# A change to a kernel

A Trainium2 kernel in raw Bass. Each change is traced through the code before it is run; then its result is given, and at the end why.

## The inputs

From the reference program:

~~~python
D_MODEL = 1024
BATCH = 1
SEQ = 128
DEPTH = 2
DEC_BATCH = 1
DEC_SEQ = 1024
PAST_LEN = 256
GRID_W = 64
N_EVEN = (DEPTH + 1) // 2
N_ODD = DEPTH // 2
MOD_CHUNKS = 6
EPS = 1e-6
CONV_DIM = D_MODEL // 2
CONV_W = 3
N_Q_HEADS = 8
N_KV_HEADS = 2
GQA_GROUP = N_Q_HEADS // N_KV_HEADS
HEAD_DIM = (D_MODEL // 2) // N_Q_HEADS
WINDOW = 128
ATTN_BLOCK = 128
ROPE_BASE = 10000.0
AB_IN = 3 * CONV_DIM + (N_Q_HEADS + 2 * N_KV_HEADS) * HEAD_DIM
AB_OUT = CONV_DIM + N_Q_HEADS * HEAD_DIM
GLA_HEADS = 4
GLA_DK = (D_MODEL // 2) // GLA_HEADS
GLA_DV = D_MODEL // GLA_HEADS
GLA_RANK = 16
GLA_GATE_NORM = 16.0
GLA_CHUNK = 64
GLA_IN = 2 * GLA_HEADS * GLA_DK + 2 * GLA_HEADS * GLA_DV + 2 * GLA_RANK
D_FF = 4 * D_MODEL
NEG_INF = -1e30
kernel_name = 'hybrid_diffusion_conv_swa_gla_step'
_drawn_inputs = setup_inputs
def setup_inputs(seed: int = 0) -> dict:
    key = jax.random.key(seed)
    ks = jax.random.split(key, 24)
    f32 = jnp.float32
    def nrm(k, shape, s):
        return jax.random.normal(k, shape, f32) * s
    return {
        'x_prompt': nrm(ks[0], (BATCH, SEQ, D_MODEL), 1.0),
        'x_sample': nrm(ks[1], (DEC_BATCH, DEC_SEQ, D_MODEL), 1.0),
        'cache_k': nrm(ks[2], (DEC_BATCH, N_EVEN, PAST_LEN, N_KV_HEADS, HEAD_DIM), 1.0),
        'cache_v': nrm(ks[3], (DEC_BATCH, N_EVEN, PAST_LEN, N_KV_HEADS, HEAD_DIM), 1.0),
        'state_fwd': nrm(ks[4], (DEC_BATCH, N_ODD, GLA_HEADS, GLA_DK, GLA_DV), 0.5),
        'state_bwd': nrm(ks[5], (DEC_BATCH, N_ODD, GLA_HEADS, GLA_DK, GLA_DV), 0.5),
        'c': nrm(ks[6], (DEC_BATCH, D_MODEL), 1.0),
        'c_ctx': nrm(ks[7], (D_MODEL,), 1.0),
        'mod_w': nrm(ks[8], (DEPTH, D_MODEL, MOD_CHUNKS * D_MODEL), D_MODEL ** -0.5),
        'mod_b': nrm(ks[9], (DEPTH, MOD_CHUNKS * D_MODEL), 0.02),
        'norm_g': 1.0 + nrm(ks[10], (DEPTH, 4, D_MODEL), 0.05),
        'ab_w_in': nrm(ks[11], (N_EVEN, D_MODEL, AB_IN), D_MODEL ** -0.5),
        'conv_w': nrm(ks[12], (N_EVEN, CONV_W, CONV_DIM), CONV_W ** -0.5),
        'attn_sink': nrm(ks[13], (N_EVEN, N_Q_HEADS), 1.0),
        'ab_w_out': nrm(ks[14], (N_EVEN, AB_OUT, D_MODEL), AB_OUT ** -0.5),
        'gla_w_in': nrm(ks[15], (N_ODD, D_MODEL, GLA_IN), D_MODEL ** -0.5),
        'gla_gate_w': nrm(ks[16], (N_ODD, 2, GLA_RANK, GLA_HEADS * GLA_DK), GLA_RANK ** -0.5),
        'gla_gate_b': nrm(ks[17], (N_ODD, 2, GLA_HEADS * GLA_DK), 0.1),
        'gla_norm_g': 1.0 + nrm(ks[18], (N_ODD, GLA_DV), 0.05),
        'gla_w_out': nrm(ks[19], (N_ODD, GLA_HEADS * GLA_DV, D_MODEL), (GLA_HEADS * GLA_DV) ** -0.5),
        'mlp_w1': nrm(ks[20], (DEPTH, D_MODEL, D_FF), D_MODEL ** -0.5),
        'mlp_w2': nrm(ks[21], (DEPTH, D_FF, D_MODEL), D_FF ** -0.5),
    }
def setup_inputs(seed=0):
    import zlib
    import numpy as np
    out = dict(_drawn_inputs(seed))
    spreads = {}
    factors = {'cache_k': 3.552,
     'cache_v': 3.131,
     'state_fwd': 25.86,
     'state_bwd': 29.274,
     'attn_sink': 8.0,
     'gla_norm_g': 8.595}
    for name, (base, spread) in spreads.items():
        noise = np.random.default_rng([zlib.crc32(name.encode()), seed]).standard_normal(out[name].shape)
        drawn = base * np.exp(spread * noise) if base else spread * noise
        out[name] = __import__('jax').numpy.asarray(drawn.astype(out[name].dtype))
    for name, factor in factors.items():
        out[name] = (out[name] * factor).astype(out[name].dtype)
    return out
~~~

## The kernel

This version passes the check below. Parts that the changes do not touch are left out, as marked.

~~~python
from contextlib import ExitStack, contextmanager
import numpy as np
import concourse.bass as bass
from concourse import mybir
ALU = mybir.AluOpType
ACT = mybir.ActivationFunctionType
F32 = mybir.dt.float32
F32R = mybir.dt.float32r
U8 = mybir.dt.uint8
AX_X = mybir.AxisListType.X
P = 128
D = 1024
DC = D // P
TILES = 9
TOK = TILES * P
GROUPS = 3
GT = TILES // GROUPS
GN = GT * P
# ... lines 19 to 28 left out
GH = 4
# ... lines 30 to 33 left out
LEVELS = [64, 32, 16, 8, 4, 2, 1]
SLOTS = 4
# ... lines 36 to 42 left out
    def last(self, sem, lag=0):
        v = self.n.get(sem.name, 0) - lag
        if self.i is not None and self.per.get(sem.name, 0):
            v = self.i * self.per[sem.name] + v
        return v
# ... lines 48 to 50 left out
    add = next
# ... lines 52 to 54 left out
        before = dict(self.n)
# ... lines 56 to 63 left out
def build(nc, io):
    base = 16512
    Q = TILES * D * 4
    RA, RB, RC, RD = (base + i * Q for i in range(4))
    RW = base + 4 * Q
    PANEL = D * 4
    RS = RW + 3 * SLOTS * PANEL
    RK = RS + 9248
    def at(name, shape, dt, offset):
        return nc.alloc_sbuf_tensor_at(name, shape, dt, offset=offset)
# ... lines 74 to 113 left out
    gk = at("gk", [P, TILES, GH, P], F32, RD + Q // 2)
    gv = at("gv", [P, TILES, D], F32, RB)
    bc_f = at("bc_f", [P, TILES, GH, P], F32, RA)
    bc_b = at("bc_b", [P, TILES, GH, P], F32, RC)
# ... lines 118 to 125 left out
    TAIL = 2 * HG
# ... lines 127 to 134 left out
    gate1 = [at("gate10", [P, 2, D], F32, RA + TAIL), at("gate11", [P, 2, D], F32, RC)]
# ... lines 136 to 142 left out
    xn = at("xn", [P, GT, D], F32, RW + 8 * PANEL)
    t_g = at("t_g", [P, D], F32, RW + 11 * PANEL)
    raw = at("raw", [P, SLOTS, DC, P], F32, RW)
    w_hi = at("w_hi", [P, SLOTS, DC, P], F32R, RW + SLOTS * PANEL)
    w_lo = at("w_lo", [P, SLOTS, DC, P], F32R, RW + 2 * SLOTS * PANEL)
    w = RW
# ... lines 149 to 165 stand in the diff
    tot_b = at("tot_b", [P, TILES, GH], F32, RS + 8704)
    dec = at("dec", [P, 2 * TILES, GH], F32, RS + 8864)
    rs4 = at("rs4", [P, TILES, 2, GH], F32, RK + 6304)
# ... lines 169 to 186 left out
    with ExitStack() as ctx:
        ps = ctx.enter_context(nc.psum_tensor("ps", [P, 8, 512], F32))
        psf = ps[:, :, :].rearrange("p b n -> p (b n)")
        def sem(name):
            return ctx.enter_context(nc.semaphore(name))
# ... lines 192 to 211 left out
        act_own = sem("act_own")
# ... lines 213 to 229 left out
        pan_used = sem("pan_used")
# ... lines 231 to 270 left out
        gla_in = sem("gla_in")
# ... lines 272 to 274 left out
        g_ln = sem("g_ln")
        g_neg = sem("g_neg")
        g_sum = sem("g_sum")
        d_ready = sem("d_ready")
        e_ready = sem("e_ready")
        xt_ready = sem("xt_ready")
        gram_ready = sem("gram_ready")
        gram_taken = sem("gram_taken")
# ... lines 283 to 288 left out
        st_ready = sem("st_ready")
# ... lines 290 to 295 left out
        ot_ready = sem("ot_ready")
        gm_hi = sem("gm_hi")
        gm_lo = sem("gm_lo")
        dec_ready = sem("dec_ready")
        gla_free = sem("gla_free")
# ... lines 301 to 303 left out
        def attention_steps():
            out = []
            for b in range(TILES):
                if b == 0:
                    tiles = [("own", 0)]
                else:
                    tiles = [("ctx", 0), ("ctx", 1)] + [("own", t) for t in (b - 1, b, b + 1) if 1 <= t < TILES]
                out += [(b, j, u, tiles) for j in range(4) for u in range(2)]
            return out
        def s_bank(step):
            return psf[:, (3 + 2 * (step % 2)) * 512:(5 + 2 * (step % 2)) * 512]
        O_BANK, MOD_BANK = 2, 7
        LATE = 2 * KINDS * DC - 2 * DC
        def half_panel(w, k):
# ... lines 318 to 323 stand in the diff
        def flat(w):
            return w[:, :, :].rearrange("p c n -> p (c n)")
# ... lines 326 to 328 left out
        def _(sp):
            T = Tally()
            def small(dst, src):
                sp.dma_start(dst, src).then_inc(const_in, 16)
# ... lines 333 to 345 left out
            with T.loop(sp, 2, [(acc_free[b], 1) for b in range(4)]) as i:
                for b in range(4):
                    sp.wait_ge(acc_free[b], T.next(acc_free[b]))
                    sp.sem_inc(sp_gate, 1)
                    sp.dma_start(mod_w[b][:], rows[i, b]).then_inc(mod_landed[b], 16)
            def panel(slot, pieces):
                sp.wait_ge(panel_split, T.next(panel_split))
                sp.sem_inc(sp_gate, 1)
                for dst, src in pieces:
                    sp.dma_start(dst, src).then_inc(raw_landed[slot], 16)
# ... lines 356 to 371 left out
            def feed(pieces):
                s = fed[0] % SLOTS
                fed[0] += 1
                sp.wait_ge(pan_used, T.next(pan_used))
                sp.sem_inc(sp_gate, 1)
                for lo, up, c0, c1, src in pieces:
                    dst = p_raw[s][lo:up, c0:c1] if c1 == DC else p_raw[s][lo:up, :, 0:2 * RANK]
                    sp.dma_start(dst, src).then_inc(pan_in[s], 16)
            def out_rows(layer, c):
                if layer:
                    src = io["gla_w_out"][0][P * c:P * (c + 1), :]
                elif c < CC:
                    src = io["ab_w_out"][0][P * c:P * (c + 1), :]
                else:
                    for u in range(2):
                        r = CONV + 4 * HD * u + HD * (c - CC)
                        yield HD * u, HD * (u + 1), 0, DC, io["ab_w_out"][0][r:r + HD, :].rearrange("p (c n) -> p c n", n=P)
                    return
                yield 0, P, 0, DC, src.rearrange("p (c n) -> p c n", n=P)
# ... lines 391 to 405 left out
            def load_x(layer, n):
                if layer == 0:
                    if n == 0:
                        sp.dma_start(xt[0][:, 0, :], io["x_prompt"][0]).then_inc(x_loaded[0], 16)
                        sp.dma_start(xt[0][:, 1:3, :], io["x_sample"][0, 0:2 * P].rearrange("(t p) d -> p t d", p=P)).then_inc(
# ... lines 411 to 414 left out
                else:
                    sp.dma_start(xt[1][:, 3 * n:3 * n + 3, :], x_d[3 * n:3 * n + 3].rearrange("t p d -> p t d")).then_inc(
                        x_loaded[n], 16)
            def out_panels(layer, first):
                for p in range(first, OP_PANELS):
                    feed(out_rows(layer, p % DC))
                    if p in (3, 5, 7):
                        load_x(layer, (p - 3) // 2)
# ... lines 423 to 443 left out
            feed([(0, P, 0, 1, gla[:, GLA_IN - 2 * RANK:].rearrange("(k p) n -> p k n", p=P))])
            for f in range(8):
                feed([(0, P, 0, DC, columns(gla[:, 0:3 * D], f))])
            for g in range(GROUPS):
                for part in range(1, 3):
# ... lines 449 to 455 stand in the diff
                sp.dma_start(io["y_sample"][0, P * (t - 1):P * t], xt[1][:, t, :]).then_inc(y_last, 16)
            sp.wait_ge(y_last, 48)
        TURNS = [0] + list(range(TILES - 1, 0, -1))
        NL = len(LEVELS)
# ... lines 460 to 468 left out
                        out.append(("S", tile, level))
# ... lines 470 to 476 left out
        FACTORS = len(factor_at)
# ... lines 478 to 493 left out
        def factor(m):
            return ps[:, E_BANK[m % 2], :].rearrange("p (h n) -> p h n", h=GH)
        def by_parity(m, s):
            return m[:, :, :].rearrange("p (m s) n -> p m s n", s=2)[:, :, s, :]
        def turned_o(s):
            return psf[:, 512:3 * 512].rearrange("p (m s n) -> p m s n", s=2, n=P)[:, :, s, :]
        def pool_gla(pool):
            pool.wait_ge(g_sum, 2 * GH)
            pool.wait_ge(acc_done[GT - 1], ACC_AFTER_GLA_IN)
            gaps = gap_order()
            for r, (kind, tile, level) in enumerate(gaps):
# ... lines 505 to 507 left out
                if kind in ("k0", "q1"):
                    b = bc_b if kind == "q1" else bc_f
                    ref = tot_b[:, tile].unsqueeze(2) if kind == "q1" else b[:, tile, :, P - 1:P]
                    nc.gpsimd.tensor_tensor(out[:], b[:, tile], ref.broadcast_to([P, GH, P]), ALU.subtract).then_inc(d_ready, 1)
                    continue
                n = LEVELS[level]
                if n == 1:
                    f, b, x = halves(bc_f[:, tile], level), halves(bc_b[:, tile], level), halves(out[:], level)
                    nc.gpsimd.tensor_tensor(x[:, :, 0, :], b[:, :, 0, :], b[:, :, 1, :], ALU.subtract)
                    nc.gpsimd.tensor_tensor(x[:, :, 1, :], f[:, :, 1, :], f[:, :, 0, :], ALU.subtract).then_inc(d_ready, 1)
# ... lines 518 to 520 left out
                nc.gpsimd.tensor_tensor(out[:, :, :].rearrange("p h (b m) -> p (h b) m", m=2 * n), v, ref.broadcast_to(v.shape),
                                        ALU.subtract).then_inc(d_ready, 1)
        @block.gpsimd
        def _(pool):
# ... lines 525 to 527 left out
            pool.sem_inc(panel_split, 3)
            def split(slot, pieces=1, width=P):
                pool.wait_ge(raw_landed[slot], T.next(raw_landed[slot], 16 * pieces))
                pool.wait_ge(panel_used, T.next(panel_used))
                nc.gpsimd.tensor_tensor(w_hi[:, slot, :, 0:width], raw[:, slot, :, 0:width],
                                        one1[:].unsqueeze(1).broadcast_to([P, DC, width]), ALU.mult).then_inc(hi_split, 1)
                pool.wait_ge(hi_split, T.next(hi_split))
                nc.gpsimd.tensor_tensor(w_lo[:, slot, :, 0:width], raw[:, slot, :, 0:width],
                                        w_hi[:, slot, :, 0:width].bitcast(F32), ALU.subtract).then_inc(panel_split, 1)
# ... lines 537 to 568 left out
        def _(act):
# ... lines 570 to 579 left out
            def own(ins):
                ins.then_inc(act_own, 1)
                act.wait_ge(act_own, T.next(act_own))
# ... lines 583 to 664 left out
            for it in range(len(steps) + 4):
                if 3 <= it < len(steps) + 3:
                    b, j, u, tiles = steps[it - 3]
# ... lines 668 to 673 left out
                if it >= 4 and steps[it - 4][2] == 1:
                    b, j, u, tiles = steps[it - 4]
# ... lines 676 to 679 left out
                if it < len(steps):
                    b, j, u, tiles = steps[it]
# ... lines 682 to 694 left out
            def panel_hi(pieces=1, width=P):
                s = split[0] % SLOTS
                split[0] += 1
                act.wait_ge(pan_in[s], T.next(pan_in[s], 16 * pieces))
                nc.scalar.activation(p_hi[s][:, :, 0:width], p_raw[s][:, :, 0:width], ACT.Copy).then_inc(pan_hi, 1)
# ... lines 700 to 714 left out
            def turn_take(bank, g, layer, kind, c):
# ... lines 716 to 720 left out
                for lo, up, cond in conds(g):
                    last = nc.scalar.activation(h32[n % 2][:, lo * P:up * P], ps[:, bank, lo * P:up * P], ACT.Identity,
# ... lines 723 to 725 left out
            def gate_take(dst, bank, q):
                act.wait_ge(gate_done, T.next(gate_done))
# ... lines 728 to 735 stand in the diff
                        for t in range(GT):
                            post_square(layer, 0, g - 1, t)
                    if p < 4:
                        gate_take(gate1[layer], p % 2, p)
                    if p == 10:
                        pre_square(layer, 0, 0)
                    if g == 2:
                        turn_take(c % 2, 0, layer, 3, c)
                    if p + 2 < OP_PANELS:
                        panel_hi(wide[(p + 2) % DC])
                    else:
                        panel_hi()
            def up_take(layer, i):
# ... lines 749 to 751 left out
                nc.scalar.activation(relu[b][:], ps[:, b, 0:GN], ACT.Relu).then_inc(up_read[b], 1)
# ... lines 753 to 829 left out
            act.wait_ge(hid_lo, GROUPS * NF)
# ... lines 831 to 853 left out
            def og_take(g):
                for t in range(GT):
# ... lines 856 to 858 left out
                    if i >= 2:
                        act.wait_ge(og_out[i % 2], 16 * (i // 2))
# ... lines 861 to 877 stand in the diff
            act.wait_ge(dve_set, 4)
            for d in range(2):
                act.dma_start(gw[d][RANK * d:RANK * (d + 1), :], io["gla_gate_w"][0, d]).then_inc(gla_in, 16)
            for q in range(2 * OP_PANELS):
                if q and q % DC == 0:
# ... lines 883 to 893 stand in the diff
            act.dma_start(st[1][:], io["state_bwd"][0, 0].rearrange("h k v -> k h v")).then_inc(st_in, 16)
            nc.scalar.activation(dec[:, 0:TILES, :], bc_f[:, :, :, P - 1], ACT.Exp, scale=1 / GATE_NORM)
            nc.scalar.activation(dec[:, TILES:2 * TILES, :], tot_b[:], ACT.Exp, scale=1 / GATE_NORM).then_inc(dec_ready, 1)
            for i in range(2):
                act.wait_ge(og_out[i], 16 * ((TILES + 1 - i) // 2))
            def exp_factor(kind, tile, level=0):
                m = factor_at[(kind, tile, level)]
                if m >= 2:
                    act.wait_ge(xt_ready, m - 1)
                s = 1 / GATE_NORM
                out = factor(m)
                if kind in ("k1", "q0"):
                    nc.scalar.activation(out, (bc_b if kind == "k1" else bc_f)[:, tile], ACT.Exp, scale=s).then_inc(e_ready, 1)
                elif kind in ("q1", "k0"):
                    r = gap_at[(kind, tile, 0)]
                    act.wait_ge(d_ready, r + 1)
                    nc.scalar.activation(out, dd[r % 4][:], ACT.Exp, scale=-s).then_inc(e_ready, 1)
# ... lines 911 to 920 left out
            def turn_take_k(bank):
                n = turns[0]
                turns[0] += 1
                act.wait_ge(khn_t, n + 1)
                if n >= 2:
                    act.wait_ge(upd_ready, n - 1)
                nc.scalar.activation(khn[n % 2][:].rearrange("p h n -> p (h n)"), ps[:, bank, :], ACT.Copy).then_inc(khn_ready, 1)
            def o_take(a):
                act.wait_ge(ob_ready, a + 1)
                nc.scalar.activation(o_b[TURNS[a]][:], psf[:, 3 * 512:5 * 512], ACT.Copy).then_inc(ob_taken, 1)
            for a, tile in enumerate(TURNS):
                if tile != 1:
                    exp_factor("k1", tile)
                for level in range(NL):
                    if LEVELS[level] > 1:
                        exp_factor("S", tile, level)
                    if level == 0:
                        if a >= 2:
                            act.wait_ge(ob_ready, a - 1)
# ... lines 940 to 953 stand in the diff
                if tile:
                    exp_factor("q1", tile)
# ... lines 956 to 961 stand in the diff
            def head_norm(tile):
                if tile:
                    act.wait_ge(o_sum, tile)
                for h in range(GH):
                    last = nc.scalar.activation(junk_n[:, h * DV:(h + 1) * DV], o_b[tile][:, h * DV:(h + 1) * DV], ACT.Square,
                                                accum_out=rs4[:, tile, 0, h:h + 1])
                own(last)
                nc.scalar.activation(rs4[:, tile, 1, :], rs4[:, tile, 0, :], ACT.Sqrt, bias=eps[:, 0:1],
                                     scale=1.0 / DV).then_inc(o_sq, 1)
            def gated_hi(tile):
                act.wait_ge(ot_ready, tile + 1)
                for s in range(2):
                    last = nc.scalar.activation(by_parity(m_hi[tile], s), turned_o(s), ACT.Copy, scale=vec2[:, 72 + s:73 + s])
                last.then_inc(gm_hi, 1)
            load_og(0)
            load_og(1)
            turn_take_k(0)
            turn_take_k(7)
            for tile in range(TILES):
                head_norm(tile)
                if tile + 2 < TILES - 1:
                    turn_take_k((0, 7)[tile % 2])
                if tile:
                    gated_hi(tile - 1)
                    if tile + 1 < TILES:
                        load_og(tile + 1)
# ... lines 988 to 993 stand in the diff
            act.sem_inc(gla_free, 1)
            out_stage(1)
            mlp(1)
            for t in range(GT):
# ... lines 998 to 1001 left out
        def _(dve):
            T = Tally()
            V = nc.vector
            def own(ins):
                ins.then_inc(dve_own, 1)
                dve.wait_ge(dve_own, T.next(dve_own))
# ... lines 1008 to 1010 left out
            for b in range(4):
                dve.sem_inc(acc_free[b], 1)
                T.add(acc_free[b])
            dve.sem_inc(sq_ready, 2)
            T.add(sq_ready, 2)
            dve.sem_inc(conv_m, 3)
            dve.sem_inc(conv_y, 1)
# ... lines 1018 to 1122 left out
            for it in range(len(steps) + 4):
                if 3 <= it < len(steps) + 3:
                    b, j, u, tiles = steps[it - 3]
# ... lines 1126 to 1132 left out
                if it >= 4 and steps[it - 4][2] == 1:
                    b, j, u, tiles = steps[it - 4]
# ... lines 1135 to 1140 left out
                if 1 <= it <= len(steps):
                    b, j, u, tiles = steps[it - 1]
# ... lines 1143 to 1148 left out
                if it < len(steps):
                    b, j, u, tiles = steps[it]
# ... lines 1151 to 1155 left out
                        if what == "own" and b and tile != b:
# ... lines 1157 to 1173 left out
            def panel_lo(width=P):
                s = split[0] % SLOTS
                split[0] += 1
                dve.wait_ge(pan_hi, T.next(pan_hi))
                V.tensor_tensor(p_lo[s][:, :, 0:width], p_raw[s][:, :, 0:width], p_hi[s][:, :, 0:width].bitcast(F32),
                                ALU.subtract).then_inc(pan_lo, 1)
            def post_add(layer, part, g, t):
# ... lines 1181 to 1186 left out
                V.scalar_tensor_tensor(out=t_g[:], in0=acc(t), scalar=r, in1=gate, op0=ALU.mult,
                                       op1=ALU.mult).then_inc(acc_read[t], 1)
# ... lines 1189 to 1193 left out
            def pre_scale(layer, part, g):
                if turned[0]:
                    dve.wait_ge(tr_done, turned[0])
                for t in range(GT):
# ... lines 1198 to 1200 left out
                    own(V.reciprocal(r, st_n[:, layer, 2 * part + 1, 1, i:i + 1]))
                    V.tensor_scalar(xn[:, t, :], xt[layer][:, i, :], r, None, ALU.mult).then_inc(xn_ready, 1)
            turned = [0]
            def turn_split(h, c):
                n = turned[0]
                turned[0] += 1
                dve.wait_ge(tr_read, T.next(tr_read))
# ... lines 1208 to 1215 stand in the diff
                        for t in range(GT):
                            post_add(layer, 0, g - 1, t)
# ... lines 1218 to 1221 left out
                    panel_lo()
            def up_split(layer, i):
                b = i % 2
                dve.wait_ge(up_read[b], T.next(up_read[b]))
                V.tensor_tensor(sqr[b][:], relu[b][:], relu[b][:], ALU.mult).then_inc(sq_ready, 1)
                dve.wait_ge(sq_ready, T.next(sq_ready))
                dve.wait_ge(hid_hi, T.next(hid_hi))
                V.tensor_tensor(hid[layer][b][1][:], sqr[b][:], hid[layer][b][0][:].bitcast(F32), ALU.subtract).then_inc(hid_lo, 1)
# ... lines 1230 to 1283 left out
            for t in range(GT):
                T.add(acc_read[t], 2 * GROUPS)
            for d in range(2):
                V.memset(gw[d][:], 0.0).then_inc(dve_set, 1)
            for p in range(3 + 5):
                panel_lo()
# ... lines 1290 to 1324 stand in the diff
                m = factor_at[(kind, tile, level)]
                a = TURNS.index(tile)
# ... lines 1327 to 1332 left out
                    out, x = xx[level % 2][0 if kind == "S" else 1][:], (gk if kind == "S" else gq)[:, tile]
# ... lines 1334 to 1344 left out
                V.tensor_tensor(out, x, factor(m), ALU.mult).then_inc(xt_ready, 1)
            def place(a, level):
# ... lines 1347 to 1350 left out
                else:
                    dve.wait_ge(gram_taken, NL * a + level)
                V.copy_predicated(att[a % 2][:], masks[:, level, :].bitcast(mybir.dt.int32).unsqueeze(1).broadcast_to([P, GH, P]),
                                  ps[:, (8 * a + 1 + level) % 2, :].rearrange("p (h n) -> p h n", h=GH)).then_inc(gram_taken, 1)
            steps_done = [0]
            def state_step(d, tile):
                dve.wait_ge(upd_ready, steps_done[0] + 1)
                if tile == 0:
                    V.tensor_copy(st[0][:].rearrange("p h v -> p (h v)"), psf[:, 5 * 512:7 * 512]).then_inc(st_ready, 1)
                else:
# ... lines 1361 to 1365 left out
                    last.then_inc(st_ready, 1)
                steps_done[0] += 1
                dve.wait_ge(st_ready, steps_done[0])
            dve.wait_ge(dec_ready, 1)
            for a, tile in enumerate(TURNS):
                if tile != 1:
                    scale("k1", tile)
                for level in range(NL):
                    if LEVELS[level] > 1:
                        scale("S", tile, level)
# ... lines 1376 to 1378 left out
                    elif a:
                        place(a - 1, NL - 1)
# ... lines 1381 to 1387 stand in the diff
                        state_step(1, TURNS[a - 1])
                if tile:
                    scale("q1", tile)
            place(TILES - 1, NL - 1)
            for x in closing(TURNS[-1]):
# ... lines 1393 to 1404 left out
            def gated_lo(tile):
                dve.wait_ge(gm_hi, tile + 1)
# ... lines 1407 to 1409 left out
                last.then_inc(gm_lo, 1)
            dve.wait_ge(ob_taken, TILES)
            dve.wait_ge(st_out, 16)
            for tile in range(TILES):
                if tile:
                    dve.wait_ge(o_ready, tile)
                    V.tensor_tensor(o_b[tile][:], psf[:, 3 * 512:5 * 512], o_b[tile][:], ALU.add).then_inc(o_sum, 1)
# ... lines 1417 to 1419 left out
                    state_step(0, tile)
# ... lines 1421 to 1426 stand in the diff
            for t in range(GT):
                post_add(1, 1, 2, t)
        @block.tensor
        def _(pe):
# ... lines 1431 to 1434 left out
            pe.sem_inc(panel_used, 2)
            def turn(out, in_):
                n = in_.shape[0]
                return M.transpose(out, in_, ident[0:n, 0:n])
            pe.wait_ge(const_in, 16 * N_CONST)
            turn(ps[:, 7, 0:124], rows1[0:124, :])
            turn(ps[:, 7, P:P + 74], rows2[0:74, :]).then_inc(vec_turned, 1)
# ... lines 1442 to 1539 left out
            for it in range(len(steps) + 3):
                if it < len(steps):
                    b, j, u, tiles = steps[it]
# ... lines 1543 to 1550 left out
                        own_t = [t for what, t in tiles if what == "own"]
# ... lines 1552 to 1557 left out
                if 2 <= it < len(steps) + 2:
                    b, j, u, tiles = steps[it - 2]
# ... lines 1560 to 1573 left out
                if it >= 3:
                    b, j, u, tiles = steps[it - 3]
# ... lines 1576 to 1636 left out
            def turn_chunk(bank, c):
                if c == 0:
                    pe.wait_ge(xn_ready, T.next(xn_ready, GT))
# ... lines 1640 to 1646 left out
            def gate_chunk(bank, layer, kind, q):
                if bank in banks:
                    pe.wait_ge(banks[bank][0], banks[bank][1])
                for j in range(4):
                    c = 4 * (q % 2) + j
                    mm = turn(ps[:, bank, j * P:(j + 1) * P], mods[:, layer, kind, c, q // 2:q // 2 + 1].broadcast_to([P, P]))
                mm.then_inc(gate_done, 1)
                T.add(gate_read)
                banks[bank] = (gate_read, T.last(gate_read))
# ... lines 1656 to 1661 stand in the diff
                    if g == 2:
                        turn_chunk(c % 2, c)
            def up(layer, g, i):
                b = i % 2
                s = next_panel()
# ... lines 1667 to 1712 left out
            parts = [0]
            def part(s, g, width=P):
                b = parts[0] % PARTS
                if parts[0] >= PARTS:
                    pe.wait_ge(part_read[b], parts[0] // PARTS)
# ... lines 1718 to 1742 left out
            for p in range(4, 9):
                s = next_panel()
                for g in range(GROUPS):
                    part(s, g)
                late[0] += 1
            for b in range(PARTS):
                pe.wait_ge(part_read[b], sum(1 for u in range(27) if u % PARTS == b))
# ... lines 1750 to 1770 stand in the diff
                pe.wait_ge(gz_read[b], uses[b])
            turns = [0]
            def turn_k(x, bank):
                turns[0] += 1
                for h in range(GH):
                    last = turn(ps[:, bank, h * P:(h + 1) * P], x[:, h, :])
                last.then_inc(khn_t, 1)
            def update(n, tile):
                pe.wait_ge(khn_ready, n + 1)
                if n:
                    pe.wait_ge(st_ready, n)
                for h in range(GH):
                    last = M.matmul(psf[:, 5 * 512 + DV * h:5 * 512 + DV * (h + 1)], khn[n % 2][:, h, :],
                                    gv[:, tile, DV * h:DV * (h + 1)], start=True, stop=True)
                last.then_inc(upd_ready, 1)
            def gram(a, i, stationary, moving):
                if i < 2 and a:
                    pe.wait_ge(gram_taken, NL * a - 1 + i)
                elif i == 2:
                    pe.wait_ge(diag_ready, a + 1)
                elif i > 2:
                    pe.wait_ge(gram_taken, NL * a + i - 2)
# ... lines 1793 to 1795 left out
            def att_out(a):
                tile = TURNS[a]
                pe.wait_ge(gram_taken, NL * (a + 1))
                if a:
                    pe.wait_ge(ob_taken, a)
                    pe.wait_ge(xt_ready, factor_at[("q1", tile, 0)] + 1)
# ... lines 1802 to 1804 left out
                if a >= 2:
                    pe.wait_ge(st_ready, a)
# ... lines 1807 to 1812 left out
            for a, tile in enumerate(TURNS):
                gram(a, 0, gk[:, tile], gq[:, tile])
                for level in range(NL):
                    pe.wait_ge(xt_ready, factor_at[("M", tile, level)] + 1)
# ... lines 1817 to 1830 stand in the diff
                if tile == 0:
                    pe.wait_ge(gram_taken, NL * TILES)
                if tile == 1:
                    pe.wait_ge(xt_ready, FACTORS)
                if tile >= 2:
                    pe.wait_ge(khn_ready, TILES - 1 + tile - 1)
                turn_k(gk[:, tile], (0, 7)[tile % 2])
            def from_state(tile):
                pe.wait_ge(xt_ready, factor_at[("q0", tile, 0)] + 1)
                if tile == 1:
                    pe.wait_ge(ob_taken, TILES)
                    pe.wait_ge(st_in, 32)
                else:
                    pe.wait_ge(o_sum, tile - 1)
                    pe.wait_ge(st_ready, TILES - 1 + tile)
                for h in range(GH):
                    last = M.matmul(psf[:, 3 * 512 + DV * h:3 * 512 + DV * (h + 1)], gq[:, tile, h, :], st[1][:, h, :],
                                    start=True, stop=True)
                last.then_inc(o_ready, 1)
            def turn_o(tile):
                pe.wait_ge(o_nrm, tile + 1)
                if tile:
                    pe.wait_ge(gm_lo, tile)
                else:
                    pe.wait_ge(xt_ready, FACTORS)
                    pe.wait_ge(gram_taken, NL * TILES)
                for c in range(DC):
                    last = turn(psf[:, 512 + c * P:512 + (c + 1) * P], oo[tile % 2][:, c * P:(c + 1) * P])
                last.then_inc(ot_ready, 1)
            turn_k0(0)
            turn_k0(1)
            for tile in range(TILES):
                if tile:
                    from_state(tile)
                if tile < TILES - 1:
                    update(TILES - 1 + tile, tile)
                if tile + 2 < TILES - 1:
                    turn_k0(tile + 2)
# ... lines 1869 to 1875 stand in the diff
    f32 = np.float32
    quarter = HD // 4
# ... lines 1878 to 1916 left out
~~~

## The check

Each version is built for the chip and then run in the instruction-level simulator with its race detector on. The run must end, and the outputs must be finite and agree with the reference within bounds. A version can fail by a data race, a semaphore race, a deadlock, NaN or inf, wrong values, a read of memory that it has not written, or a refusal by the build. The simulator fills memory that was never written with NaN and refuses most reads of bytes that still belong to an earlier tile.

## Change 1, to the kernel above

~~~diff
--- before.py
+++ after.py
@@ -149,17 +149,17 @@
     st = [at(f"st{i}", [P, GH, DV], F32, w + 4096 * i) for i in range(2)]
     dd = [at(f"dd{i}", [P, GH, P], F32, w + 8192 + 2048 * i) for i in range(4)]
     xx = [[at(f"xx{i}{x}", [P, GH, P], F32, w + 16384 + 4096 * i + 2048 * x) for x in range(2)] for i in range(2)]
-    og = [at(f"og{i}", [P, D], F32, w + 16384 + 4096 * i) for i in range(2)]
+    og = [at(f"og{i}", [P, D], F32, o) for i, o in enumerate((w + 45056, RS))]
     qh = at("qh", [P, GH, P], F32, w + 24576)
     kh = at("kh", [P, GH, P], F32, w + 26624)
     khn = [at(f"khn{i}", [P, GH, P], F32, w + 28672 + 2048 * i) for i in range(2)]
     att = [at(f"att{i}", [P, GH, P], F32, w + 32768 + 2048 * i) for i in range(2)]
-    oo = [at(f"oo{i}", [P, D], F32, o) for i, o in enumerate((w + 36864, w + 8192))]
+    oo = [at(f"oo{i}", [P, D], F32, o) for i, o in enumerate((w + 36864, w + 32768))]
     tile_at = [w + 40960] + [RA + 18432 + 4096 * i for i in range(4)] + [RC + 18432 + 4096 * i for i in range(4)]
     o_b = [at(f"o_b{i}", [P, D], F32, tile_at[i]) for i in range(TILES)]
     m_hi = [at(f"m_hi{i}", [P, DC, P], F32R, tile_at[i]) for i in range(TILES)]
     m_lo = [at(f"m_lo{i}", [P, DC, P], F32R, RB + 4096 * i) for i in range(TILES)]
-    g_x = at("g_x", [P, TOK], F32, w + 32768)
+    g_x = [at(f"g_x{i}", [P, TOK], F32, o) for i, o in enumerate((w + 32768, RA + 18432))]
     g_l = at("g_l", [P, TOK], F32, w + 37376)
     gw = [at("gw0", [2 * RANK, GH * P], F32, w + 41984), at("gw1", [2 * RANK, GH * P], F32, RK + 3104)]
     masks = at("masks", [P, len(LEVELS), P], F32, RS)
@@ -318,6 +318,10 @@
             return w[:, 2 + k % 2].rearrange("p c n -> p (c n)").rearrange("p (a n) -> p a n", a=2)
         def acc(t):
             return psf[:, (2 + 2 * t) * 512:(4 + 2 * t) * 512]
+        Z_FIRST = 12
+        def z_step(q, step):
+            i, s = divmod(q - step - Z_FIRST, 4)
+            return i if s == 0 and 0 <= i < 2 * GH else None
         ACC_AFTER_GLA_IN = 2 * GROUPS + 2 * GROUPS
         UNROLLED = ((26, 16, 16), (26, 4, 4))
         OP_PANELS = GROUPS * DC
@@ -449,7 +453,10 @@
                     for c in range(DC):
                         feed([(0, P, 0, DC, gla[P * c:P * (c + 1), part * D:(part + 1) * D].rearrange("p (c n) -> p c n", n=P))])
             sp.wait_ge(gla_free, 1)
-            out_panels(1, 0)
+            feed(out_rows(1, 0))
+            feed(out_rows(1, 1))
+            sp.wait_ge(gla_free, 2)
+            out_panels(1, 2)
             mlp_panels(1)
             for t in range(6, TILES):
                 sp.wait_ge(x_new, 27 + t + 1)
@@ -728,8 +735,9 @@
                 nc.scalar.activation(dst[:, q // 2, 512 * (q % 2):512 * (q % 2 + 1)], ps[:, bank, :], ACT.Copy).then_inc(gate_read, 1)
             def out_stage(layer):
                 wide = [1] * CC + [2 - layer] * CC
-                panel_hi()
-                panel_hi()
+                if layer == 0:
+                    panel_hi()
+                    panel_hi()
                 for p in range(OP_PANELS):
                     g, c = p // DC, p % DC
                     if g and c == 0:
@@ -861,17 +869,20 @@
                     nc.scalar.activation(og_s[i % 2][:], acc(t), ACT.Silu).then_inc(acc_read[t], 1)
                     act.wait_ge(acc_read[t], T.next(acc_read[t]))
                     act.dma_start(og_d[3 * g + t], og_s[i % 2][:]).then_inc(og_out[i % 2], 16)
-            def z_take(i):
-                if i:
-                    act.wait_ge(g_sum, i)
-                for n in range(GROUPS):
+            def z_take(i, parts):
+                if i >= 2:
+                    act.wait_ge(g_sum, i - 1)
+                for n in parts:
                     b = (3 * i + n) % 2
                     act.wait_ge(gz_done[b], T.next(gz_done[b]))
-                    nc.scalar.activation(g_x[:, GN * n:GN * (n + 1)], ps[:, b, 0:GN], ACT.Identity,
+                    nc.scalar.activation(g_x[i % 2][:, GN * n:GN * (n + 1)], ps[:, b, 0:GN], ACT.Identity,
                                          bias=vec2[:, 64 + i:65 + i]).then_inc(gz_read[b], 1)
-            def z_log(i):
+            def z_exp(i):
                 act.wait_ge(g_neg, i + 1)
-                own(nc.scalar.activation(g_l[:], g_l[:], ACT.Exp))
+                nc.scalar.activation(g_l[:], g_l[:], ACT.Exp).then_inc(act_own, 1)
+                T.add(act_own)
+            def z_ln(i):
+                act.wait_ge(act_own, T.last(act_own))
                 nc.scalar.activation(g_l[:], g_l[:], ACT.Ln, bias=1.0).then_inc(g_ln, 1)
             for t in range(GT):
                 T.add(acc_read[t], 2 * GROUPS)
@@ -883,11 +894,14 @@
                     (v_take if q // DC % 2 else og_take)((q // DC - 1) // 2)
                 if q and q < 2 * OP_PANELS - 2:
                     panel_hi()
-                i = (q - 2 * DC) // 4
-                if i >= 0 and q % 4 == 1:
-                    z_take(i)
-                if i >= 0 and q % 4 == 3:
-                    z_log(i)
+                if z_step(q, 2) is not None:
+                    z_take(z_step(q, 2), (0, 1))
+                if z_step(q, 3) is not None:
+                    z_take(z_step(q, 3), (2,))
+                if z_step(q, 4) is not None:
+                    z_exp(z_step(q, 4))
+                if z_step(q, 5) is not None:
+                    z_ln(z_step(q, 5))
             og_take(GROUPS - 1)
             act.wait_ge(g_sum, 2 * GH)
             act.dma_start(masks[:], io["c_masks"]).then_inc(mask_in, 16)
@@ -940,14 +954,14 @@
                         act.wait_ge(gram_ready, 8 * a + 1)
                         nc.scalar.activation(att[a % 2][:].rearrange("p h n -> p (h n)"), ps[:, 0, :], ACT.Copy,
                                              scale=2.0).then_inc(diag_ready, 1)
-                    if level == 2 and a:
-                        o_take(a - 1)
                     exp_factor("M", tile, level)
+                    if level == 0 and a:
+                        turn_take_k(3)
                     if level == 1 and a:
                         for x in closing(TURNS[a - 1]):
                             exp_factor(*x)
-                    if level == 3 and tile != 1:
-                        turn_take_k(3)
+                    if level == 4 and a:
+                        o_take(a - 1)
                     if level == 5 and a == 1:
                         act.wait_ge(st_ready, 1)
                         act.dma_start(io["new_state_bwd"][0, 0].rearrange("h k v -> k h v"), st[0][:]).then_inc(st_out, 16)
@@ -956,6 +970,8 @@
             for x in closing(TURNS[-1]):
                 exp_factor(*x)
             o_take(TILES - 1)
+            act.wait_ge(xt_ready, FACTORS)
+            act.sem_inc(gla_free, 1)
             act.dma_start(st[1][:], io["state_fwd"][0, 0].rearrange("h k v -> k h v")).then_inc(st_in, 16)
             def load_og(tile):
                 act.dma_start(og[tile % 2][:], og_d[tile]).then_inc(og_in[tile % 2], 16)
@@ -988,6 +1004,8 @@
                 if tile == 1:
                     act.wait_ge(st_ready, TILES)
                     act.dma_start(io["new_state_fwd"][0, 0].rearrange("h k v -> k h v"), st[0][:]).then_inc(st_out, 16)
+                if tile >= TILES - 2:
+                    panel_hi()
             gated_hi(TILES - 1)
             act.wait_ge(gm_lo, TILES)
             act.wait_ge(st_out, 32)
@@ -1208,8 +1226,9 @@
                 own(V.tensor_scalar(h[0][:, c, :], h32[n % 2][:], 1.0, None, ALU.mult))
                 V.tensor_tensor(h[1][:, c, :], h32[n % 2][:], h[0][:, c, :].bitcast(F32), ALU.subtract).then_inc(h_ready, 1)
             def out_stage(layer):
-                panel_lo()
-                panel_lo()
+                if layer == 0:
+                    panel_lo()
+                    panel_lo()
                 for p in range(OP_PANELS):
                     g, c = p // DC, p % DC
                     if g and c == 0:
@@ -1290,35 +1309,39 @@
             def z_neg(i):
                 for b in range(2):
                     dve.wait_ge(gz_read[b], sum(1 for u in range(3 * (i + 1)) if u % 2 == b))
-                V.scalar_tensor_tensor(out=g_l[:], in0=g_x[:], scalar=-1.0, in1=g_x[:], op0=ALU.mult,
-                                       op1=ALU.min).then_inc(g_neg, 1)
-            def z_scan(i):
+                x = g_x[i % 2][:]
+                V.scalar_tensor_tensor(out=g_l[:], in0=x, scalar=-1.0, in1=x, op0=ALU.mult, op1=ALU.min).then_inc(g_neg, 1)
+            def z_scan(i, tiles):
                 d, h = i // GH, i % GH
-                dve.wait_ge(g_ln, i + 1)
-                own(V.scalar_tensor_tensor(out=g_x[:], in0=g_x[:], scalar=0.0, in1=g_l[:], op0=ALU.min, op1=ALU.subtract))
-                if d:
-                    V.memset(bc_b[:, :, h, 0:1], 0.0)
-                for tile in range(TILES):
-                    g = g_x[:, tile * P:(tile + 1) * P]
+                x = g_x[i % 2]
+                if tiles[0] == 0:
+                    dve.wait_ge(g_ln, i + 1)
+                    own(V.scalar_tensor_tensor(out=x[:], in0=x[:], scalar=0.0, in1=g_l[:], op0=ALU.min, op1=ALU.subtract))
+                    if d:
+                        V.memset(bc_b[:, :, h, 0:1], 0.0)
+                for tile in tiles:
+                    g = x[:, tile * P:(tile + 1) * P]
                     if d == 0:
                         last = V.tensor_tensor_scan(bc_f[:, tile, h, :], ones[:], g, 0.0, ALU.mult, ALU.add)
                     else:
                         last = V.tensor_tensor_scan(bc_b[:, tile, h, 1:P], ones[:, 0:P - 1], g[:, 0:P - 1], 0.0,
                                                     ALU.mult, ALU.add)
+                if tiles[-1] < TILES - 1:
+                    return
                 if d:
                     own(last)
                     last = V.tensor_tensor(tot_b[:, :, h:h + 1], bc_b[:, :, h, P - 1:P],
-                                           g_x[:].rearrange("p (t n) -> p t n", n=P)[:, :, P - 1:P], ALU.add)
+                                           x[:].rearrange("p (t n) -> p t n", n=P)[:, :, P - 1:P], ALU.add)
                 last.then_inc(g_sum, 1)
             for q in range(2 * OP_PANELS):
                 if q and q < 2 * OP_PANELS - 2:
                     panel_lo()
-                i = (q - 2 * DC) // 4
-                if i >= 0 and q % 4 == 2:
-                    z_neg(i)
-                if i > 0 and q % 4 == 0:
-                    z_scan(i - 1)
-            z_scan(2 * GH - 1)
+                if z_step(q, 3) is not None:
+                    z_neg(z_step(q, 3))
+                if z_step(q, 6) is not None:
+                    z_scan(z_step(q, 6), range(0, 5))
+                if z_step(q, 7) is not None:
+                    z_scan(z_step(q, 7), range(5, TILES))
             dve.wait_ge(g_sum, 2 * GH)
             dve.wait_ge(acc_done[GT - 1], ACC_AFTER_GLA_IN)
             def scale(kind, tile, level=0):
@@ -1381,7 +1404,7 @@
                     if level == 1 and a:
                         for x in closing(TURNS[a - 1]):
                             scale(*x)
-                    if level == 3 and a:
+                    if level == 4 and a:
                         dve.wait_ge(ob_ready, a)
                         if a == 2:
                             dve.wait_ge(st_in, 16)
@@ -1421,6 +1444,8 @@
                 gate_head(tile)
                 if tile:
                     gated_lo(tile - 1)
+                if tile >= TILES - 2:
+                    panel_lo()
             gated_lo(TILES - 1)
             out_stage(1)
             mlp(1)
@@ -1656,6 +1681,8 @@
             def out_stage(layer, lhs):
                 for p in range(OP_PANELS):
                     g, c = p // DC, p % DC
+                    if layer and c == 0:
+                        pe.wait_ge(gm_lo, GT * (g + 1))
                     rows_panel(next_panel(), lambda x, t: lhs(x, 3 * g + t, c), c == 0, c == DC - 1)
                     if p < 4:
                         gate_chunk(p % 2, layer, 2, p)
@@ -1750,21 +1777,24 @@
             for b in (6, 7):
                 pe.wait_ge(*banks.pop(b))
             uses = [0, 0]
-            def z_project(i):
+            def z_project(i, parts):
                 d, h = i // GH, i % GH
-                for n in range(GROUPS):
+                for n in parts:
                     b = (3 * i + n) % 2
                     if uses[b]:
                         pe.wait_ge(gz_read[b], uses[b])
                     uses[b] += 1
                     M.matmul(ps[:, b, 0:GN], gw[d][:, h * P:(h + 1) * P], r_t[:, GN * n:GN * (n + 1)],
                              start=True, stop=True).then_inc(gz_done[b], 1)
-            pe.wait_ge(gla_in, 32)
             for q in range(2 * OP_PANELS):
                 g, c = q // (2 * DC), q % DC
                 rows_panel(next_panel(), lambda x, t: hx[g][x][:, c, t * P:(t + 1) * P], c == 0, c == DC - 1)
-                if q >= 2 * DC and q % 4 == 0:
-                    z_project((q - 2 * DC) // 4)
+                if z_step(q, 0) is not None:
+                    if q == Z_FIRST:
+                        pe.wait_ge(gla_in, 32)
+                    z_project(z_step(q, 0), (0, 1))
+                if z_step(q, 1) is not None:
+                    z_project(z_step(q, 1), (2,))
             for t in range(GT):
                 pe.wait_ge(acc_read[t], acc_uses[t])
             for b in range(2):
@@ -1817,14 +1847,13 @@
                     x = xx[level % 2]
                     gram(a, 1 + level, x[0] if LEVELS[level] > 1 else gk[:, tile], x[1])
                     if level == 1 and a:
+                        update(a - 1, TURNS[a - 1])
                         att_out(a - 1)
-                    if level == 2 and tile != 1:
+                    if level == 5 and tile != 1:
                         pe.wait_ge(xt_ready, factor_at[("k1", tile, 0)] + 1)
                         if a:
                             pe.wait_ge(ob_taken, a)
                         turn_k(kh, 3)
-                    if level == 4 and tile != 1:
-                        update(a, tile)
             att_out(TILES - 1)
             def turn_k0(tile):
                 pe.wait_ge(xt_ready, factor_at[("k0", tile, 0)] + 1)
@@ -1869,7 +1898,8 @@
                 if tile:
                     turn_o(tile - 1)
             turn_o(TILES - 1)
-            pe.wait_ge(gm_lo, TILES)
+            pe.wait_ge(gm_hi, GT)
+            pe.wait_ge(gm_lo, GT)
             out_stage(1, lambda x, tile, c: (m_hi, m_lo)[x][tile][:, c, :])
             mlp(1)
 def tables():
~~~

### Trace

1. The diff, hunk by hunk.
- Layout: `og` to w+45056 and RS; `oo[1]` to w+32768; second `g_x` at RA+18432.
- `Z_FIRST`/`z_step`: new schedule for the gate projections.
- SP: two `out_rows` feeds after `gla_free` 1, the rest after 2.
- ACT/DVE `out_stage`: the two initial splits only for layer 0; for layer 1 they move to tiles 7 and 8.
- `z_take`, `z_exp`, `z_ln`, `z_neg`, `z_scan`, `z_project`: cut into steps over banks 0 and 1.
- Tile loop: `turn_take_k(3)` to level 0 of the next turn, `o_take` and `state_step` to level 4, `turn_k` to level 5, `update` to level 1 of the next turn.
- ACT: waits `xt_ready` FACTORS, then increments `gla_free`.
- PE `out_stage`: `gm_lo` wait per group; the wait in front of it shrinks from `TILES` to `GT`.

2. Layout. `masks` takes 7*128*4 = 3584 bytes at RS, under `og[1]`. Its last reader is `place(8, 6)`. `load_og(1)` follows `o_take(8)`, which waits `ob_ready`, and `att_out(8)` waits `gram_taken` NL*9, so it is ordered. `oo[1]` covers `att`, and DVE first waits `ob_taken` TILES. `g_x[1]` ends at RA+23040, below RA+TAIL if HG is 12288. The places of `og_s` and `junk_n` are left out.

3. Schedule of z. Item i projects at q=12+4i and 13+4i, is taken at 14 and 15, negated at 15, exp at 16, ln at 17, scanned at 18 and 19. For i=7 the last scan is q=47, the last trip of 48. All eight items run.

4. Do the shared buffers clash? At q=19 `z_neg(1)` writes `g_l`; `z_scan(0)` read `g_l` at q=18 inside `own(...)`. `z_take(2)` at q=22 rewrites `g_x[0]` after `act.wait_ge(g_sum, i - 1)` = 1, given by the second half of scan 0. At a middle item, i=4, `z_take` at q=30 waits `g_sum` 3, given by scan 2 at q=27. In `z_ln`, `T.last(act_own)` is the exp's count: exp falls on q%4==0, so no take with its own increments lies between exp and ln.

5. Does `z_scan(0)` write `bc_f` at RA before PE has finished group 0's `hx`, if that lies there? Its projection was at q=12, which alone proves nothing. At q=18, though, DVE has passed `panel_lo`. The gla feeds number 1+8+48 = 57, of which 45 are split in the loop, so at q the panel q+2 = 20 is split. Its slot was panel 16's, so the feed's `pan_used` wait carries rows 0..15. The definition of `hx` is left out; the chain orders it.

6. Can z deadlock? PE at q=13 needs u=0 read, which ACT does at q=14 after splitting panel 16, needing panel 12 released; that row is already done. ACT at q=16 needs `g_neg` 1, from DVE at q=15, needing panel 13 released: done too. For i=2, ACT q=22 needs DVE q=19, whose panel 21 needs row 17, and PE blocks no earlier than q=21. No cycle.

7. Tile loop, a=1: PE turned `kh` to bank 3 at level 5 of a=0. ACT takes it at level 0 (`khn_ready` 1); PE `update(0)` waits that at level 1, then `att_out(0)` overwrites banks 3 and 4. The read of bank 3 is therefore earlier. `o_take(0)` at level 4 gives `ob_taken` 1, which PE awaits before `turn_k` at level 5. Middle a=4: `turn_take_k` has n=3 and waits `upd_ready` 2, so `khn[1]`'s earlier reader is done. Last a=8: `update(7)`, then `state_step` gives `st_ready` 8, which `att_out(8)` waits for. Each count is met.

8. Is `kh` rewritten under `turn_k`? The k1 scale of turn a+1 may need a wait on `khn_t`; the lines before `out, x = xx...` are left out, so nothing is decided there.

9. Early panels. `gla_free` 1 follows `xt_ready` FACTORS and `o_take(8)`, so `dd`, `xx`, `qh` and `kh` have no reader left. `st` and `khn` are still live; the addresses of `p_raw` and the slot number at that point are left out. `panel_hi` at tile 7 follows `gated_hi(6)`, hence PE's `update(15, 7)`, so `khn` is dead by the splits. The split counts agree: two at tiles 7 and 8, then 22 in the loop.

10. The PE end. It issues `turn_o(TILES - 1)`, then `pe.wait_ge(gm_hi, GT)` and `pe.wait_ge(gm_lo, GT)`, values 3. Both already hold, since `turn_o(8)` waited `gm_lo` 8. Next `out_stage(1)`: p=0, c=0 waits `gm_lo` GT*1 = 3, also met.

`next_panel` concerns panel 0, split by DVE at the end of tile 7, before tile 8's work.

11. Which PSUM do these touch? `turn_o` writes `psf[:, 512 + c * P:...]`, c=0..7, columns 512..1535: banks 1 and 2. ACT reads them in `gated_hi(8)` through `turned_o`, `psf[:, 512:3*512]`, after `ot_ready` 9. `rows_panel` accumulates into `acc(t)`: `acc(0)` is columns 1024..2047, banks 2 and 3. So p=0 writes bank 2, the upper half of tile 8's turned output.

12. Does anything hold those matmuls until ACT has read bank 2? Reading tile 8 is signalled by `gm_hi` 9 and `gm_lo` 9. The old `pe.wait_ge(gm_lo, TILES)` was that barrier. The new first wait for 9 is at g=2, p=16. Could `acc_read` stand in? Its latest counts belong to the `v_take`/`og_take` readers and were awaited right after the gla loop. `gate_chunk` guards banks 0 and 1 only, after the matmuls of p. `o_nrm` 9 covers banks 3 and 4, not bank 2.

ACT also runs `panel_hi` of panel 1 at tile 8 before `gated_hi(8)`, giving PE more room. The Trainium skill's PSUM page says a TensorE write and a ScalarE read of one bank and quadrant at once collide with no arbitration, so a guard by bank is needed. None is printed; the inside of `rows_panel` is left out, but no printed semaphore for tile 8's read is waited for there.

13. Operands of m_hi for group 0 are ready at `gm_lo` 3, and groups 1 and 2 at 6 and 9, so the lhs side is right. Only the PSUM side lost its order.

14. Weighing. The z pipeline and the moved updates close; step 8 and the slot addresses stay unseen. The first output matmuls into bank 2 are unordered with `gated_hi(8)`'s read of it on every schedule. The detector should report that as a race before any wrong value in tile 8 is compared. Forecast: a data race on PSUM bank 2.

Verdict before the run: it fails with a data race (chance of passing: 6 in 100).

### Result

The version failed with a data race.

~~~text
PsumBankConflict: PSUM bank conflict (core 0): Activation READ(ps) and the earlier PE WRITE(ps) both use PSUM bank 2, partitions 0-31, and nothing orders them: the earlier instruction is PE instruction #9517 and engine Activation is only synchronized with PE instructions through #9516.
Prior Instruction I-19711 :  PE Matmult wait:S[acc_read0]>=12 out=[dt.float32@ps_set+1024:[[4096, 128], [1, 512]]] in=[dt.float32r@p_hi1_155_set:[[1024, 128], [1, 512]], dt.float32r@m_hi0_192_set:[[1024, 128], [1, 128]]] start_tensor_calc=True stop_tensor_calc=False tile_size=(128, 128) tile_position=(0, 0)  update:S[pan_used]++1
Current Instruction I-5391 : ACT Activation wait:S[ot_ready]>=9 out=[dt.float32r@m_hi8_200_set:[[1024, 128], [256, 4], [1, 128]]] in=[dt.float32@ps_set+512:[[4096, 128], [256, 4], [1, 128]], 0, dt.float32@vec2_222_set+72:[[128, 128], [1, 1]], 0] func=ActivationFunctionType.Copy 
~~~

## Trying a fix

Steps 11 and 12 found it: PE #9517, guarded by `acc_read0>=12`, wrote bank 2 unordered with ACT's `gated_hi(8)` read (`ot_ready>=9`). PE needs the last read's release before `out_stage(1)`; `gm_lo` 9 follows `gm_hi` 9 and covers bank 1's `gate_chunk` too.

~~~diff
--- before.py
+++ after.py
@@ -1900,5 +1900,5 @@
             turn_o(TILES - 1)
             pe.wait_ge(gm_hi, GT)
-            pe.wait_ge(gm_lo, GT)
+            pe.wait_ge(gm_lo, TILES)
             out_stage(1, lambda x, tile, c: (m_hi, m_lo)[x][tile][:, c, :])
             mlp(1)
~~~

`gated_lo(8)` waits for `gm_hi` 9 before it gives `gm_lo` 9, so both readers of the turned output finish before PE writes bank 1 or 2. The early splits need only panels 0 and 1, released by `gla_free` 1, so no wait cycle appears. The early feeds and z steps stay as they are. A later fault in left-out slot addresses could still show, but most of the new schedule precedes the failing instruction. Chance of passing: 87 in 100.

The patched version passed the check.

The run confirms that the check finds nothing more; no hunk was tested alone, and the patched version was not run on a chip. The fault is cured. The per-group waits are now all no-ops; those for 3 and 6 already were, since `turn_o(8)` waits for `gm_lo` 8. Group 0 can no longer start before `gm_lo` 9. The forecast's "both readers" guesses that left-out lines of `gated_lo` read PSUM, and the early feeds also wait for `pan_used`.

## Why change 1 failed

The deciding rule, no unordered access by two engines to one bank and quadrant, is in the message and in the Trainium skill's PSUM page. Before the change, `pe.wait_ge(gm_lo, TILES)` protected these lines: it read as an operand wait but also released the PSUM banks.

A run on a chip could give wrong values: where the two accesses overlap in time, the page reports `PSUM_COLLISION` and mostly wrong reads for TensorE write against ScalarE read.

The trace in hindsight. Steps 11 and 12 decided it. Step 9's 22 splits in the loop count only the output panels: the printed ACT loop calls `panel_hi` on all 24 trips. Steps 2, 5, 8 and 9 left places undecided or leaned on left-out lines (`og_s`, `junk_n`, `hx`, the `kh` wait, `p_raw`). The patched version keeps the changed lines there, and its run reported no fault; that settles nothing about the chip. Step 12 noted that `gate_chunk` guards banks 0 and 1 only after the matmuls, but did not follow its own p=1 write to bank 1 against the same read: likely a second conflict, not shown by a run, which the patched wait also covers.

To carry over. When a wait in front of a matmul stage is lowered or split, check which PSUM banks it also protected. Each pending access by another engine, read or write, to a bank and quadrant that the matmuls write must still be ordered against them.
